# A change to a kernel

A Trainium2 kernel in raw Bass. Each change is traced through the code before it is run; then its result is given, and at the end why.

## The inputs

From the reference program:

~~~python
D_MODEL = 1024
BATCH = 1
SEQ = 1024
DEPTH = 1
POOL_WINDOWS = (2, 4, 8, 16)
N_POOL_GROUPS = len(POOL_WINDOWS)
POOL_WIDTH = D_MODEL
POOL_GROUP = POOL_WIDTH // N_POOL_GROUPS
HEAD_DIM = 64
N_Q_HEADS = D_MODEL // HEAD_DIM
N_KV_HEADS = 2
GQA_GROUP = N_Q_HEADS // N_KV_HEADS
WINDOW = 128
BLOCK = 128
ROPE_DIM = HEAD_DIM // 4
ROPE_THETA = 500000.0
Q_WIDTH = N_Q_HEADS * HEAD_DIM
KV_WIDTH = N_KV_HEADS * HEAD_DIM
D_FF = 2816
CONV_WIDTH = 3
EPS = 1e-6
IN_WIDTH = POOL_WIDTH + Q_WIDTH + 2 * KV_WIDTH + 2 * D_MODEL
DEPTH_2 = 2
CTX_LEN = 256
GRID_W = 64
Q_BLOCK = 128
ROPE_THETA_2 = 10000.0
NORM_EPS = 1e-6
N_MIXERS = 2
GQA_HEADS = 16
GQA_KV_HEADS = 4
GQA_GROUP_2 = GQA_HEADS // GQA_KV_HEADS
GQA_HEAD_DIM = 64
GQA_WIDTH = GQA_HEADS * GQA_HEAD_DIM
GQA_KV_WIDTH = GQA_KV_HEADS * GQA_HEAD_DIM
GQA_IN_COLS = 2 * GQA_KV_WIDTH + 2 * GQA_WIDTH
GQA_CTX_COLS = 2 * GQA_KV_WIDTH
MLA_HEADS = 16
MLA_NOPE = 64
MLA_ROPE = 32
MLA_V = 64
MLA_Q_LORA = 384
def setup_inputs(seed=0):
    out = dict(first_inputs(seed))
    for name, value in second_inputs(seed + 1).items():
        if name != "x":
            out[name + "_2"] = value
    return out
def setup_inputs(seed=0):
    import zlib
    import numpy as np
    out = dict(_drawn_inputs(seed))
    spreads = {}
    factors = {'b_gate': 2.956,
     'q_norm': 8.0,
     'k_norm': 8.0,
     'sinks': 8.0,
     'conv_b': 4.179,
     'ctx_2': 8.0,
     'c_ctx_2': 4.734,
     'l0_b_mod_2': 8.0,
     'l0_norm_2': 8.0,
     'l0_q_norm_2': 8.0,
     'l0_k_norm_2': 8.0,
     'l1_b_mod_2': 8.0,
     'l1_norm_2': 8.0,
     'l1_kv_a_norm_2': 8.0,
     'l1_q_a_norm_2': 8.0,
     'l1_w_q_b_2': 5.495,
     'l1_q_norm_2': 8.0,
     'l1_k_nope_norm_2': 8.0,
     'l1_k_rope_norm_2': 8.0}
    for name, (base, spread) in spreads.items():
        noise = np.random.default_rng([zlib.crc32(name.encode()), seed]).standard_normal(out[name].shape)
        drawn = base * np.exp(spread * noise) if base else spread * noise
        out[name] = __import__('jax').numpy.asarray(drawn.astype(out[name].dtype))
    for name, factor in factors.items():
        out[name] = (out[name] * factor).astype(out[name].dtype)
    return out
~~~

## The kernel

This version passes the check below. Parts that the changes do not touch are left out, as marked.

~~~python
from contextlib import ExitStack
import numpy as np
import concourse.bass as bass
from concourse import mybir
F32 = mybir.dt.float32
R32 = mybir.dt.float32r
I32 = mybir.dt.int32
ALU = mybir.AluOpType
ACT = mybir.ActivationFunctionType
AX = mybir.AxisListType
P = 128
D = 1024
KT = D // P
S = 1024
CTX = 256
N = S + CTX
C = 512
DFF = 2816
FT = DFF // P
EPS = 1e-6
# ... lines 21 to 24 left out
LN_EXP = "natural_log_exp_and_others"
CHUNKS_X = [(0, C), (C, C)]
CHUNKS_ALL = [(0, C), (C, C), (S, CTX)]
# ... lines 28 to 47 left out
for _g, (_f0, _nf) in enumerate(FFN_GROUPS):
# ... lines 49 to 56 stand in the diff
class Stream:
    def __init__(self, spec, p0, u0):
        self.name, self.array, self.first, self.panels, self.cols, upp = spec
        self.units_of = {"kv": [2, 8], "l0_v": [10, 0], "l1_a": [2, 2, 2, 3, 3, 3], "l1_knv": [0] * 4, "l1_qg": [4, 2] * 8}.get(self.name) or [upp] * self.panels
        self.upp = upp
        self.p0, self.u0 = p0, u0
        self.units = sum(self.units_of)
# ... lines 64 to 69 left out
STREAM = {s.name: s for s in STREAMS}
# ... lines 71 to 74 left out
EVAC_CREDIT = 4
def mixed_program(nc, A, out):
    ctx = ExitStack()
    with ctx:
        def sem(name):
            return ctx.enter_context(nc.semaphore(name))
        def dram(name, shape):
            return nc.dram_tensor(name, shape, F32, kind="Internal").ap()
        class Scope:
            def __init__(self):
                self.stack = ExitStack()
            def sb(self, name, shape, dt=F32, side="left"):
                return self.stack.enter_context(nc.sbuf_tensor(name, shape, dt, side=side))
            def close(self):
                self.stack.close()
# ... lines 90 to 94 left out
        MOD = base.sb("MOD", [P, 48, 2])
        MOD_A = [base.sb(f"MOD_A{l}", [P, KT, 2]) for l in range(2)]
        ident = base.sb("ident", [P, P], R32)
        ident_f = base.sb("ident_f", [P, P])
        ones = base.sb("ones", [P, P], R32)
        blocks = base.sb("blocks", [P, P], R32)
        zero = base.sb("zero", [P, 1])
# ... lines 102 to 104 left out
        PD = [ctx.enter_context(nc.psum_tensor(f"PD{b}", [P, C], F32)) for b in range(2)]
        BANK = [PB[0][:, :], PB[1][:, :], PB[2][:, :], PMX[:, 0:C], PMX[:, C:2 * C], PMX[:, 2 * C:3 * C]]
        SIDE = [PD[0][:, :], PD[1][:, :]]
        def vec(name, k=0, rows=P):
            at = VEC_AT[name] + k
            return VEC[0:rows, at:at + 1]
        gate_d = dram("gate_d", (KT, P, N))
# ... lines 112 to 118 left out
        units_done = sem("units_done")
        unit_evac = sem("unit_evac")
# ... lines 121 to 124 left out
        def end_phase(eng, name, wait=True):
            k = ended[name] = ended.get(name, 0) + 1
            eng.drain().then_inc(pe_phase_end if name == "pe" else phase_end, 1)
            if wait:
                wait_phase(eng, k, name != "pe")
        def wait_phase(eng, k, on_pe=True):
            eng.wait_ge(phase_end, 3 * k)
            if on_pe:
                eng.wait_ge(pe_phase_end, k)
        def pairs(eng, count, body, peel=False):
            if peel:
                body(0, False)
            if count > 1 + peel:
                with eng.Fori(int(peel), count - 1) as i:
                    body(i, False)
            body(count - 1, True)
# ... lines 141 to 149 left out
        def split_panel(pool, st, s, pair, used, idx):
            pool.wait_ge(w_loaded[s], pair * 16 + 16)
            if used is not None:
                pool.wait_ge(units_done, used)
            z = zero[:, 0:1].to_broadcast([P, st.cols])
            pool.tensor_tensor(w_hi[s][:, 0:st.cols], w_stage[s][:, 0:st.cols], z, ALU.add).then_inc(w_hi_done, 1)
# ... lines 156 to 170 stand in the diff
                if beside is not None:
                    beside(i)
                load_next(sp, st, i, last)
            pairs(sp, st.panels // 2, body)
        def split3(pe, ps, wh, wl, xh, xl, first, last):
            pe.matmul(ps, wh, xh, start=first, stop=False)
            pe.matmul(ps, wh, xl, start=False, stop=False)
# ... lines 178 to 184 stand in the diff
                return split3(pe, BANK[bank][:, 0:n], w_hi[s][:, w], w_lo[s][:, w], HH[:, k, o:o + n], HL[:, k, o:o + n],
                              k == 0, k == kt - 1)
            def together():
                for s in range(2):
                    pe.wait_ge(w_split, SPLIT_CREDIT + st.p0 + s + 1)
                pe.wait_ge(unit_evac, EVAC_CREDIT + st.u0)
                for k in range(kt):
# ... lines 192 to 197 stand in the diff
                        for k in range(kt):
# ... lines 199 to 205 stand in the diff
                    if u % 2 == 0:
# ... lines 207 to 221 left out
            def body(i, last):
# ... lines 223 to 225 left out
                for s in range(2):
                    pe.wait_ge(w_split, i * 2 + (SPLIT_CREDIT + st.p0 + s + 1))
                    for c, (o, n) in enumerate(chunks):
                        u = s * len(chunks) + c
                        unit_begin(pe, i * st.upp * 2 + (st.u0 + u), banks)
                        for k in range(kt):
# ... lines 232 to 237 stand in the diff
            pairs(pe, st.panels // 2, body, peel=first is not None)
# ... lines 239 to 245 stand in the diff
                    dve.wait_ge(units_done, i * U + (st.u0 + u + 1))
                    x = (X if to is None else to)[:, bass.ds(i * 2 + s, 1), o:o + n].rearrange("p o n -> p (o n)")
                    ps = BANK[u % banks][:, 0:n]
                    if gate is None:
                        dve.tensor_tensor(x, ps, x, ALU.add).then_inc(unit_evac, 1)
                    else:
                        dve.scalar_tensor_tensor(out=x, in0=ps, scalar=gate(i * 2 + s, c), in1=x, op0=ALU.mult,
# ... lines 253 to 258 stand in the diff
        setup.close()
# ... lines 260 to 312 left out
        norm_sems = [sem(f"norm_{x}") for x in ("squares", "sum", "rsqrt", "scaled", "hi", "lo")]
        norms_before = [0, 0]
        class Norm:
# ... lines 316 to 369 left out
            def ready(self, pe):
                return lambda c, k: pe.wait_ge(self.lo, self.j0 + c * self.kt + k + 1)
            def dve(self, dve):
                for ci, (o, n) in enumerate(self.chunks):
                    dve.wait_ge(self.rs, 2 * (self.c0 + ci) + 2)
                    def low(k):
                        j = ci * self.kt + k
                        dve.wait_ge(self.hi, self.j0 + j + 1)
                        dve.scalar_tensor_tensor(out=self.HL[:, k, o:o + n], in0=self.T[j % 2][:, 0:n],
                                                 scalar=self.shift(k, ci), in1=self.HH[:, k, o:o + n].bitcast(F32),
                                                 op0=ALU.add, op1=ALU.subtract).then_inc(self.lo, 1)
                    for k in range(self.kt):
# ... lines 382 to 384 left out
                        elif self.j0:
                            dve.wait_ge(self.lo, self.j0)
                        dve.scalar_tensor_tensor(out=self.T[j % 2][:, 0:n], in0=self.src[:, self.first + k, o:o + n],
                                                 scalar=self.gain(k, ci), in1=self.RS[ci % 2][:, 0:n],
                                                 op0=ALU.mult, op1=ALU.mult).then_inc(self.t, 1)
# ... lines 390 to 395 stand in the diff
        HH = h1.sb("h1_hi", [P, KT, S], R32, "right")
        HL = h1.sb("h1_lo", [P, KT, S], R32, "right")
# ... lines 398 to 409 left out
        UP, SA, SB = [pool_scope.sb(f"pool_{x}", [P, PAD + S]) for x in ("u", "sa", "sb")]
# ... lines 411 to 494 left out
            def __init__(self, name, scope):
                def two(what, dt=F32):
                    return [scope.sb(f"{name}_{what}{b}", [P, C], dt) for b in range(2)]
                self.ZG, self.SQ, self.RS = two("zg"), two("sq"), two("rs")
                self.QH, self.QL = two("qh", R32), two("ql", R32)
                self.ZS, self.T1 = scope.sb(f"{name}_zs", [P, C]), scope.sb(f"{name}_t1", [P, C])
        head_sems = [sem(f"heads_{x}") for x in ("squares", "mean", "rsqrt", "link", "split", "stored0", "stored1")]
# ... lines 502 to 561 left out
        def body_units(st, chunks, per_panel=1):
            return [(s, m, c, o, n) for s in range(2) for m in range(per_panel) for c, (o, n) in enumerate(chunks)]
        def lagged(eng, st, U, begin, finish, finish_first=False):
# ... lines 565 to 574 left out
        def heads_act(act, hd, st, chunks, banks, per_panel=1):
# ... lines 576 to 583 left out
        def heads_dve(dve, hd, st, chunks, per_panel=1):
# ... lines 585 to 587 left out
            def body(i, last):
                for u in range(U):
                    hd.dve_finish(dve, i * U + (EVAC_CREDIT + st.u0 + u + 1), i * U + u, u % 2, units[u][3], units[u][4],
                                  i * (U // 2) + u // 2)
            pairs(dve, st.panels // 2, body)
        def heads_pe(pe, hd, st, chunks, banks, HH, HL, kt=KT, per_panel=1, width=P, ready=None):
# ... lines 594 to 609 left out
        def heads_sp(sp, hd, st, chunks, stores, per_panel=1):
            units = body_units(st, chunks, per_panel)
            U = len(units)
            def body(i, last):
                load_next(sp, st, i, last)
                for u, (s, m, c, o, n) in enumerate(units):
                    rows, hi, lo = stores(i, s, m, o, n)
                    hd.sp_store(sp, i * U + u, u % 2, hi, lo, rows, n)
# ... lines 618 to 622 left out
            def __init__(self, name, scope, width):
                self.width = width
                self.VH = [scope.sb(f"{name}_hi{b}", [P, width], R32) for b in range(2)]
                self.VL = [scope.sb(f"{name}_lo{b}", [P, width], R32) for b in range(2)]
                self.hi, self.stored = sem(f"{name}_hi"), [sem(f"{name}_stored{b}") for b in range(2)]
# ... lines 628 to 642 left out
            def act(self, act, st, panels, tiles, u_first, banks):
                for j, _ in enumerate(self.units(tiles, panels)):
                    act.wait_ge(units_done, st.u0 + u_first + j + 1)
                    if j >= 2:
                        act.wait_ge(self.stored[j % 2], 32 * (j // 2))
                    act.activation(self.VH[j % 2][:, :], BANK[(u_first + j) % banks][:, 0:self.width], ACT.Copy).then_inc(self.hi, 1)
            def dve(self, dve, st, panels, tiles, u_first, banks):
                for j, _ in enumerate(self.units(tiles, panels)):
                    dve.wait_ge(self.hi, j + 1)
                    dve.tensor_tensor(self.VL[j % 2][:, :], BANK[(u_first + j) % banks][:, 0:self.width],
                                      self.VH[j % 2][:, :].bitcast(F32), ALU.subtract).then_inc(unit_evac, 1)
# ... lines 654 to 775 left out
        swa.close()
# ... lines 777 to 782 stand in the diff
        a1_q = [sem(f"swa_q_loaded{q}") for q in range(2)]
        x_back = sem("x_back")
# ... lines 785 to 1155 left out
        class MixSplit:
            def __init__(self, name, scope, src, n):
                self.src, self.n = src, n
                self.H = scope.sb(f"{name}_hi", [P, KT, n], R32)
                self.L = scope.sb(f"{name}_lo", [P, KT, n], R32)
                self.hi, self.lo = sem(f"{name}_hi_done"), sem(f"{name}_lo_done")
            def act(self, act):
                for k in range(KT):
                    act.activation(self.H[:, k, :], self.src[:, k, 0:self.n], ACT.Copy).then_inc(self.hi, 1)
            def dve(self, dve):
                for k in range(KT):
# ... lines 1167 to 1174 stand in the diff
        out1 = Scope()
        split1 = MixSplit("mix1", out1, MIX, S)
        out1.close()
        mix1.close()
# ... lines 1179 to 1199 stand in the diff
            conds_sp(sp, cond_s)
            ring_sp(sp, STREAM["out"], lambda i: mods_sp(sp, i, mod_w))
# ... lines 1202 to 1207 stand in the diff
            dve.wait_ge(x_back, 16 * KT)
            add_residual(dve, STREAM["out"], CHUNKS_X, 4, beside=mods_beside(dve, 0))
        def ffn_sp(sp):
            for g in range(len(FFN_GROUPS)):
                ring_sp(sp, STREAM[f"up{g}"])
                ring_sp(sp, STREAM[f"down{g}"], (lambda i: mods_sp(sp, i + (4 * g + 4), mod_w)) if g < MODS_IN else None)
# ... lines 1214 to 1222 stand in the diff
                st = STREAM[f"up{g}"]
                act.wait_ge(unit_evac, EVAC_CREDIT + st.u0)
                with act.Fori(0, nf) as i:
                    for u in range(4):
                        s, c = divmod(u, 2)
                        act.wait_ge(units_done, i * 4 + (st.u0 + u + 1))
                        if c == 0:
                            act.wait_ge(conv_step, i * 6 + (6 * f0 + 3 * s + 3))
                        act.activation(CU[s][:, 2 + c * C:2 + c * C + C], BANK[u], ACT.Copy).then_inc(unit_evac, 1)
# ... lines 1232 to 1237 stand in the diff
            dve.sem_inc(conv_step, CR_CONV)
            dve.sem_inc(hidden, CR_HID)
            for g, (f0, nf) in enumerate(FFN_GROUPS):
                st = STREAM[f"up{g}"]
                with dve.Fori(0, nf) as i:
# ... lines 1243 to 1258 left out
                    dve.tensor_tensor(h, CY[0][:, :], CY[1][:, :], ALU.mult).then_inc(hidden, 1)
                    dve.wait_ge(hidden, i * 3 + (3 * f0 + CR_HID + 1))
# ... lines 1261 to 1285 stand in the diff
                    load_next(sp, self.st, i, last)
                    for u in range(self.U):
# ... lines 1288 to 1298 stand in the diff
            return ([scope.sb(f"{name}_k{a}{q}", [kr[a], N], R32, side) for a in range(2)],
                    [scope.sb(f"{name}_q{a}{q}", [qr[a], nq], R32, side) for a in range(2)],
                    [scope.sb(f"{name}_v{a}{q}", [P, N // P, P], R32, side) for a in range(2)])
        class Attention:
            LAG = 3
            def __init__(self, name, scope, chunks, keys, scale, layout, mix, first):
# ... lines 1305 to 1360 left out
                def body(i, last):
                    for k in range(self.LAG, self.SB + self.LAG):
                        if k < self.SB or not last:
                            step(i + k // self.SB, k % self.SB, last)
                        finish(i, k - self.LAG)
# ... lines 1366 to 1417 left out
            def pe(self, pe):
# ... lines 1419 to 1422 left out
                SB, NC = self.SB, self.NC
# ... lines 1424 to 1483 left out
            def act(self, act):
# ... lines 1485 to 1487 left out
                SB, NC = self.SB, self.NC
# ... lines 1489 to 1519 left out
            def low(self, eng, i, k):
                n = self.chunks[self.steps[k][1]][1]
                eng.wait_ge(self.hi, i * self.SB + (k + 1))
                eng.tensor_tensor(self.PL[k % 4][:, 0:n], self.PF[k % 4][:, 0:n], self.PH[k % 4][:, 0:n].bitcast(F32),
                                  ALU.subtract).then_inc(self.lo_dve if self.dve_lo(k) else self.lo_pool, 1)
            def pool(self, pool):
                pool.sem_inc(self.lo_pool, self.n_pool)
                def body(i, last):
                    for k in range(self.SB):
                        if not self.dve_lo(k):
                            self.low(pool, i, k)
                pairs(pool, HEADS // 2, body)
            def dve(self, dve):
                SB, NC, R = self.SB, self.NC, 2 * self.NT
# ... lines 1534 to 1566 left out
                def step(i, k, last):
# ... lines 1568 to 1571 left out
                                diag(i, c, g, tile)
# ... lines 1573 to 1590 stand in the diff
        MASK_GQA = [r ^ 16 for r in range(32)]
        heads_q0 = Heads(24, hb0, P, 64, vec("l0_q_gain"), blocks[:, :], TAB0, MASK_GQA)
        heads_k0 = Heads(6, hb0, P, 64, vec("l0_k_gain"), blocks[:, :], TAB0, MASK_GQA)
# ... lines 1594 to 1610 stand in the diff
            dve.wait_ge(tables_loaded, 32)
# ... lines 1612 to 1642 left out
        MIX0 = mix0.sb("MIX0", [P, KT, N], side="right")
        tmp = Scope()
# ... lines 1645 to 1647 left out
        tmp = Scope()
        mod_w0 = [tmp.sb(f"mod_w0{s}", [P, 1024])[:, :] for s in range(2)]
        cond_s0 = [tmp.sb(f"cond_s0{j}", [P, 1024])[:, :] for j in range(2)]
        split_l0 = MixSplit("mix_l0", tmp, MIX0, N)
        tmp.close()
        mix0.close()
        def l0out_sp(sp):
            st = STREAM["l0_out"]
            conds_sp(sp, cond_s0)
            def body(i, last):
                mods_sp(sp, i * 2 + 16, mod_w0)
                load_next(sp, st, i, last)
                mods_sp(sp, i * 2 + 17, mod_w0)
            pairs(sp, st.panels // 2, body)
# ... lines 1662 to 1679 stand in the diff
        EH = lora.sb("l1_hi", [P, KT, N], R32)
        EL = lora.sb("l1_lo", [P, KT, N], R32)
        QAH, QAL = [lora.sb(f"qa_{x}", [P, 3, S], R32) for x in ("hi", "lo")]
# ... lines 1683 to 1691 stand in the diff
        lat = Scope()
        TAB1 = [lat.sb(f"l1_table{t}", [P, N], side="right") for t in range(2)]
# ... lines 1694 to 1700 stand in the diff
        tmp = Scope()
        norm_qa = Norm("norm_qa", tmp, CHUNKS_X, lambda k, c: vec("l1_qa_gain", k), no_shift, QAH, QAL, RAW, 0, 3, 3 * P, 2)
        tmp.close()
        tmp = Scope()
# ... lines 1705 to 1708 left out
        tmp = Scope()
# ... lines 1710 to 1763 left out
        def park_sp(sp):
            for k in range(KT):
                sp.dma_start(x_d[k], X[:, k, 0:S]).then_inc(x_parked, 16)
        def l1a_sp(sp):
            st = STREAM["l1_a"]
# ... lines 1769 to 1774 stand in the diff
                load_panel(sp, st, idx)
        L1A_UNITS = [(s, c) for s in range(6) for c in range(2 if s < 3 else 3)]
        def l1a_pe(pe):
# ... lines 1778 to 1785 left out
            pe.wait_ge(unit_evac, EVAC_CREDIT + st.u0)
            ready = l1norm.ready(pe)
            for c in range(2):
# ... lines 1789 to 1794 stand in the diff
                s, c = L1A_UNITS[u]
# ... lines 1796 to 1807 left out
        def l1a_act(act):
# ... lines 1809 to 1822 left out
            act.wait_ge(unit_evac, EVAC_CREDIT + st.u0 + 12)
            norm_kv.act(act)
# ... lines 1825 to 1830 stand in the diff
            norm_qa.dve(dve)
# ... lines 1832 to 2094 left out
            def body(i, last):
                for u in range(4):
                    o, n = CHUNKS_X[u % 2]
                    heads_ql.dve_finish(dve, i * 6 + (EVAC_CREDIT + st.u0 + u + 1), i * 4 + u, u % 2, o, n, i * 2 + u // 2)
# ... lines 2099 to 2102 left out
        tmp = Scope()
        mla = Attention("mla", tmp, CHUNKS_X, (range(NT), range(NT)), 96 ** -0.5, "mla", MIX1, mla_first)
        tmp.close()
        tmp = Scope()
# ... lines 2107 to 2129 left out
        def _(sp):
# ... lines 2131 to 2142 left out
            swa_sp(sp)
# ... lines 2144 to 2152 stand in the diff
            l0k_sp(sp)
# ... lines 2154 to 2159 left out
            end_phase(sp, "sp")
# ... lines 2161 to 2167 stand in the diff
            end_phase(sp, "sp")
# ... lines 2169 to 2174 left out
        def _(act):
# ... lines 2176 to 2185 left out
            end_phase(act, "act")
# ... lines 2187 to 2196 stand in the diff
            l0k_act(act)
# ... lines 2198 to 2211 stand in the diff
# ... lines 2212 to 2218 left out
        def _(dve):
# ... lines 2220 to 2233 left out
# ... lines 2234 to 2240 stand in the diff
            end_phase(dve, "dve")
# ... lines 2242 to 2250 left out
            end_phase(dve, "dve")
# ... lines 2252 to 2258 stand in the diff
            end_phase(dve, "dve")
# ... lines 2260 to 2267 left out
        def _(pe):
# ... lines 2269 to 2272 left out
            end_phase(pe, "pe", wait=False)
            heads_pe(pe, heads_q1, STREAM["q"], CHUNKS_X, 4, HH, HL)
            end_phase(pe, "pe", wait=False)
            kv1_pe(pe)
# ... lines 2277 to 2289 stand in the diff
            l0k_pe(pe)
# ... lines 2291 to 2304 stand in the diff
            end_phase(pe, "pe", wait=False)
# ... lines 2306 to 2311 left out
        def _(pool):
            setup_pool(pool)
            for name in ("u", "pool", "q", "kv"):
# ... lines 2315 to 2327 stand in the diff
def _panels(w, width, kt=None):
# ... lines 2329 to 2334 left out
def _axial(rot):
# ... lines 2336 to 2342 left out
    ones, zeros = np.ones((rot, CTX)), np.zeros((rot, CTX))
# ... lines 2344 to 2395 left out
    down = a["w_down"][0]
# ... lines 2397 to 2440 left out
~~~

## The check

Each version is built for the chip and then run in the instruction-level simulator with its race detector on. The run must end, and the outputs must be finite and agree with the reference within bounds. A version can fail by a data race, a semaphore race, a deadlock, NaN or inf, wrong values, a read of memory that it has not written, or a refusal by the build. The simulator fills memory that was never written with NaN and refuses most reads of bytes that still belong to an earlier tile. The race detector takes semaphore waits and drains, with what follows from them, as order. Queue order serves between TensorE's matmuls and transposes, except in the row-tile case below; on another engine it does not order a compute instruction's write after an earlier compute instruction's read, whatever the distance. It also counts as data races, when nothing orders them, two engines on one PSUM bank and 32-partition quadrant, reads included; two matmuls from different row tiles of one tiling mode into one bank and quadrant; and two Pool instructions in which different Q7 cores both read or both write the same 16 partitions, the cores being counted from each operand's start partition. A wait on an engine's compute instruction covers its earlier compute instructions. Most reads of SBUF or PSUM bytes last written under another tensor's name are refused, padding included.

## Change 1, to the kernel above

~~~diff
--- before.py
+++ after.py
@@ -49,8 +49,9 @@
     PLAN.append((f"up{_g}", "w_up", 2 * _f0, 2 * _nf, 1024, 2))
     PLAN.append((f"down{_g}", "w_down" if _nf == 6 else "w_down_last", 8 * _g if _nf == 6 else 0, 8, _nf * P, 2))
 PLAN += [
+    ("l0_g1", "l0_w_g", 0, 4, 1024, 3),
     ("l0_q", "l0_w_q", 0, 8, 1024, 3), ("l0_k", "l0_w_k", 0, 2, 1024, 3), ("l0_v", "l0_w_v", 0, 2, 1024, None),
-    ("l0_g", "l0_w_g", 0, 8, 1024, 3), ("l0_out", "l0_w_o", 0, 8, 1024, 3),
+    ("l0_g2", "l0_w_g", 4, 4, 1024, 3), ("l0_out", "l0_w_o", 0, 8, 1024, 3),
     ("l1_a", "l1_w_a", 0, 6, 1024, None), ("l1_knv", "l1_w_knv", 0, 4, 1024, None), ("l1_qg", "l1_w_qg", 0, 16, 1024, None),
     ("l1_out", "l1_w_o", 0, 8, 1024, 2),
 ]
@@ -156,15 +157,23 @@
             pool.wait_ge(w_hi_done, idx + (st.p0 + 1))
             pool.tensor_tensor(w_lo[s][:, 0:st.cols], w_stage[s][:, 0:st.cols],
                                w_hi[s][:, 0:st.cols].bitcast(F32), ALU.subtract).then_inc(w_split, 1)
-        def split_stream(pool, st):
+        def split_stream(pool, st, norm=None):
+            if norm is not None:
+                norm.pool_begin(pool)
             def body(i, last):
                 for s in range(2):
+                    if last and s and norm is not None:
+                        for x in range(norm.nch - 1):
+                            norm.pool_add(pool, i, s, x)
                     if not last:
                         split_panel(pool, st, s, i + (st.p0 // 2 + 1), i * (2 * st.upp) + (st.u0 + (s + 1) * st.upp),
                                     i * 2 + 2 + s)
                     elif st.next is not None:
                         done = st.u0 + sum(st.units_of[:st.panels - 1 + s])
                         split_panel(pool, st.next, s, st.next.p0 // 2, done, s)
+                    if norm is not None:
+                        for x in range(norm.nch - 1 if last and s else 0, norm.nch):
+                            norm.pool_add(pool, i, s, x)
             pairs(pool, st.panels // 2, body)
         def ring_sp(sp, st, beside=None):
             def body(i, last):
@@ -178,7 +187,7 @@
             return pe.matmul(ps, wl, xh, start=False, stop=last)
         def unit_begin(pe, n, bank_lag):
             pe.wait_ge(unit_evac, n + (EVAC_CREDIT + 1 - bank_lag))
-        def project(pe, st, chunks, HH, HL, banks, kt=KT, ready=None, beside=None, first=None):
+        def project(pe, st, chunks, HH, HL, banks, kt=KT, ready=None, beside=None, first=None, sums=None, tail=None):
             def product(s, c, k, bank):
                 o, n = chunks[c]
                 w = slice(k * P, (k + 1) * P)
@@ -192,6 +201,9 @@
                     ready(0, k)
                     for s in range(2):
                         mm = product(s, 0, k, s * len(chunks))
+                    for c in range(1, len(chunks)):
+                        if sums is not None and k == 3 * c:
+                            sums(c)
                 mm.then_inc(units_done, 1)
                 for s in range(2):
                     for c in range(1, len(chunks)):
@@ -199,7 +211,7 @@
                             if s == 0:
                                 ready(c, k)
                             mm = product(s, c, k, s * len(chunks) + c)
-                        mm.then_inc(units_done, 1 + s)
+                        mm.then_inc(units_done, 2 if s and c == 1 else 1)
             def last_k_after():
                 held = 3 if kt == 6 else 4
                 for u in range(4):
@@ -232,6 +244,8 @@
                             if ready is not None and s == 0:
                                 ready(c, k)
                             mm = product(s, c, k, u % banks)
+                            if tail is not None and last and (u, k) == tail:
+                                sums(0)
                         mm.then_inc(units_done, 1)
                 if beside is not None:
                     beside(i)
@@ -239,7 +253,7 @@
         def add_residual(dve, st, chunks, banks, gate=None, beside=None, to=None):
             U = 2 * len(chunks)
             dve.wait_ge(unit_evac, EVAC_CREDIT + st.u0)
-            with dve.Fori(0, st.panels // 2) as i:
+            def body(i, last):
                 for u in range(U):
                     s, c = divmod(u, len(chunks))
                     o, n = chunks[c]
@@ -253,6 +267,7 @@
                                                  op1=ALU.add).then_inc(unit_evac, 1)
                     if beside is not None:
                         beside(i, u)
+            pairs(dve, st.panels // 2, body)
         setup = Scope()
         const_f = setup.sb("const_f", [P, 384])
         const_ready = sem("const_ready")
@@ -390,6 +405,93 @@
                         if k:
                             low(k - 1)
                     low(self.kt - 1)
+        ahead_sems = [sem(f"ahead_{x}") for x in ("squares", "added", "sums", "rsqrt", "scaled", "hi", "lo")]
+        ahead_before = [0, 0, 1]
+        class NormAhead:
+            def __init__(self, st, chunks, gain, shift, T):
+                self.st, self.chunks, self.gain, self.shift = st, chunks, gain, shift
+                self.order = [2, 0, 1] if len(chunks) > st.upp else list(range(len(chunks)))
+                self.nch = len(chunks)
+                self.T = T
+                self.sq, self.acc, self.sum, self.rs, self.t, self.hi, self.lo = ahead_sems
+                self.j0, self.c0, self.a0 = ahead_before
+                ahead_before[0] += KT * len(chunks)
+                ahead_before[1] += len(chunks)
+                ahead_before[2] += KT * len(chunks) + 1
+            def into(self, HH, HL):
+                self.HH, self.HL = HH, HL
+            def act_squares(self, act):
+                U, upp = 2 * self.nch, self.st.upp
+                def square(i, u):
+                    s, c = u // self.nch, self.order[u % self.nch]
+                    o, n = self.chunks[c]
+                    if c < upp:
+                        act.wait_ge(unit_evac, i * (2 * upp) + (EVAC_CREDIT + self.st.u0 + s * upp + c + 1))
+                    act.wait_ge(self.acc, i * U + (self.a0 + u))
+                    act.activation(SQ[u % 2][:, 0:n], X[:, bass.ds(i * 2 + s, 1), o:o + n].rearrange("p o n -> p (o n)"),
+                                   ACT.Square).then_inc(self.sq, 1)
+                def body(i, last):
+                    for u in range(U):
+                        if last and u == U - 1:
+                            act.preload_act_table_set(LN_EXP)
+                            self.act_rsqrt(act, 0)
+                        square(i, u)
+                pairs(act, KT // 2, body)
+            def pool_begin(self, pool):
+                if self.a0 == 1:
+                    pool.sem_inc(self.acc, 1)
+                pool.wait_ge(units_done, self.st.u0)
+                pool.memset(ACC[:, :], 0.0).then_inc(self.acc, 1)
+            def pool_add(self, pool, i, s, x):
+                U = 2 * self.nch
+                u, c = s * self.nch + x, self.order[x]
+                o, n = self.chunks[c]
+                pool.wait_ge(self.sq, i * U + (self.j0 + u + 1))
+                pool.wait_ge(self.acc, i * U + (self.a0 + u + 1))
+                pool.tensor_tensor(ACC[:, o:o + n], ACC[:, o:o + n], SQ[u % 2][:, 0:n], ALU.add).then_inc(self.acc, 1)
+            def pe_sum(self, pe, c):
+                o, n = self.chunks[c]
+                if c == 2:
+                    pe.wait_ge(self.rs, 2 * self.c0 + 2)
+                pe.wait_ge(self.acc, self.a0 + 1 + (KT - 1) * self.nch + self.order.index(c) + 1)
+                pe.matmul(SIDE[c % 2][:, 0:n], ones[:, :].bitcast(F32), ACC[:, o:o + n], start=True, stop=True).then_inc(self.sum, 1)
+            def act_rsqrt(self, act, c):
+                o, n = self.chunks[c]
+                r = ACC[:, o:o + n]
+                act.wait_ge(self.sum, self.c0 + c + 1)
+                act.activation(r, SIDE[c % 2][:, 0:n], ACT.Ln, bias=EPS, scale=1.0 / D).then_inc(self.rs, 1)
+                act.wait_ge(self.rs, 2 * (self.c0 + c) + 1)
+                act.activation(r, r, ACT.Exp, scale=-0.5).then_inc(self.rs, 1)
+            def act(self, act):
+                act.preload_act_table_set(LN_EXP)
+                for c, (o, n) in enumerate(self.chunks):
+                    for k in range(KT):
+                        j = self.j0 + c * KT + k
+                        act.wait_ge(self.t, j + 1)
+                        act.activation(self.HH[:, k, o:o + n], self.T[k % 2][:, 0:n], ACT.Identity,
+                                       bias=self.shift(k, c)).then_inc(self.hi, 1)
+                        if k == 6 and c + 1 < len(self.chunks):
+                            self.act_rsqrt(act, c + 1)
+            def ready(self, pe):
+                return lambda c, k: pe.wait_ge(self.lo, self.j0 + c * KT + k + 1)
+            def dve(self, dve):
+                for c, (o, n) in enumerate(self.chunks):
+                    dve.wait_ge(self.rs, 2 * (self.c0 + c) + 2)
+                    def low(k):
+                        j = self.j0 + c * KT + k
+                        dve.wait_ge(self.hi, j + 1)
+                        dve.scalar_tensor_tensor(out=self.HL[:, k, o:o + n], in0=self.T[k % 2][:, 0:n],
+                                                 scalar=self.shift(k, c), in1=self.HH[:, k, o:o + n].bitcast(F32),
+                                                 op0=ALU.add, op1=ALU.subtract).then_inc(self.lo, 1)
+                    for k in range(KT):
+                        j = self.j0 + c * KT + k
+                        if j >= 2:
+                            dve.wait_ge(self.lo, j - 1)
+                        dve.scalar_tensor_tensor(out=self.T[k % 2][:, 0:n], in0=X[:, k, o:o + n], scalar=self.gain(k, c),
+                                                 in1=ACC[:, o:o + n], op0=ALU.mult, op1=ALU.mult).then_inc(self.t, 1)
+                        if k:
+                            low(k - 1)
+                    low(KT - 1)
         mix1 = Scope()
         MIX = mix1.sb("MIX", [P, KT, S])
         h1 = Scope()
@@ -777,6 +879,8 @@
         h1.close()
         x_scope = Scope()
         X = x_scope.sb("X", [P, KT, N], side="right")
+        ACC = x_scope.sb("norm_acc", [P, N], side="right")
+        SQ = [x_scope.sb(f"norm_sq{b}", [P, C], side="right") for b in range(2)]
         a1 = {x: sem("swa_" + x) for x in (
             "masks", "const", "kv", "max", "masked", "link", "mlink", "tlink", "diag", "bcast", "row", "scores", "exp", "hi",
             "lo", "pv", "den", "rden", "fin", "gate_link", "gate", "gated")}
@@ -1167,8 +1271,9 @@
                     dve.wait_ge(self.hi, k + 1)
                     dve.tensor_tensor(self.L[:, k, :], self.src[:, k, 0:self.n], self.H[:, k, :].bitcast(F32),
                                       ALU.subtract).then_inc(self.lo, 1)
-            def pe(self, pe, st, chunks, banks):
-                project(pe, st, chunks, self.H, self.L, banks, ready=lambda c, k: pe.wait_ge(self.lo, k + 1))
+            def pe(self, pe, st, chunks, banks, sums=None, tail=None):
+                project(pe, st, chunks, self.H, self.L, banks, ready=lambda c, k: pe.wait_ge(self.lo, k + 1),
+                        sums=sums, tail=tail)
         mods = Scope()
         mod_w = [mods.sb(f"mod_w{s}", [P, 1024], side="right")[:, :] for s in range(2)]
         cond_s = [mods.sb(f"cond_s{j}", [P, 1024], side="right")[:, :] for j in range(2)]
@@ -1179,21 +1284,28 @@
         ffn = Scope()
         FH = ffn.sb("ffn_hi", [P, KT, S], R32)
         FL = ffn.sb("ffn_lo", [P, KT, S], R32)
-        n2 = Scope()
-        norm2 = Norm("norm2", n2, CHUNKS_X, lambda k, c: vec("ffn_norm", k), lambda k, c: zero[:, :], FH, FL, X)
-        n2.close()
         HIDH = ffn.sb("hidden_hi", [P, 6, S], R32)
         HIDL = ffn.sb("hidden_lo", [P, 6, S], R32)
         CU = [ffn.sb(f"conv_in{s}", [P, 2 + S]) for s in range(2)]
         CY = [ffn.sb(f"conv_out{s}", [P, S]) for s in range(2)]
+        norm2 = NormAhead(STREAM["out"], CHUNKS_X, lambda k, c: vec("ffn_norm", k), lambda k, c: zero[:, :],
+                          [CY[b][:, 0:C] for b in range(2)])
+        norm2.into(FH, FL)
         MODS_IN = len(FFN_GROUPS) - 1
         conv_pad, conv_step, silu_done, hidden = sem("conv_pad"), sem("conv_step"), sem("silu_done"), sem("hidden")
         CR_CONV, CR_HID = 6, 3
         ffn.close()
         mods.close()
+        def modulated(l):
+            return (lambda k, c: MOD_A[l][:, k, c // 2:c // 2 + 1],
+                    lambda k, c: MOD[:, 24 * l + k, c // 2:c // 2 + 1])
+        n0 = Scope()
+        T0 = [n0.sb(f"l0norm_t{b}", [P, C], side="right")[:, :] for b in range(2)]
+        l0norm = NormAhead(STREAM[f"down{MODS_IN}"], CHUNKS_ALL, *modulated(0), T0)
+        n0.close()
         def mods_beside(dve, m0):
             def beside(i, u):
-                if u % 2:
+                if u % 2 == 0:
                     mods_dve(dve, i + m0, u // 2, mod_w, cond_s)
             return beside
         def out_sp(sp):
@@ -1202,6 +1314,7 @@
         def out_act(act):
             split1.act(act)
             conds_act(act, cond_s, 1)
+            norm2.act_squares(act)
         def out_dve(dve):
             split1.dve(dve)
             dve.wait_ge(cond_ready, 2)
@@ -1214,9 +1327,10 @@
         def ffn_pe(pe):
             for g, (f0, nf) in enumerate(FFN_GROUPS):
                 project(pe, STREAM[f"up{g}"], CHUNKS_X, FH, FL, 4, ready=norm2.ready(pe) if g == 0 else None,
-                        first="together" if g == 0 else None)
+                        first="together" if g == 0 else None, sums=lambda c: norm2.pe_sum(pe, c))
                 project(pe, STREAM[f"down{g}"], CHUNKS_X, HIDH, HIDL, 4, kt=nf,
                         ready=lambda c, k: pe.wait_ge(hidden, CR_HID + 3 * (f0 + k + 1)), first="last_k_after")
+            l0norm.pe_sum(pe, 0)
         def ffn_act(act):
             act.wait_ge(conv_pad, 2)
             for g, (f0, nf) in enumerate(FFN_GROUPS):
@@ -1232,6 +1346,7 @@
                         if u == 2:
                             act.wait_ge(conv_step, i * 6 + (6 * f0 + CR_CONV + 3))
                             act.activation(CY[0][:, :], CY[0][:, :], ACT.Silu).then_inc(silu_done, 1)
+            l0norm.act_squares(act)
         def ffn_dve(dve):
             for s in range(2):
                 dve.memset(CU[s][:, 0:2], 0.0).then_inc(conv_pad, 1)
@@ -1261,25 +1376,33 @@
                     dve.tensor_tensor(CY[1][:, :], CY[0][:, :], CY[1][:, :], ALU.mult).then_inc(hidden, 1)
                     dve.wait_ge(hidden, i * 3 + (3 * f0 + CR_HID + 2))
                     dve.tensor_tensor(l, CY[1][:, :], h.bitcast(F32), ALU.subtract).then_inc(hidden, 1)
+                if g == MODS_IN:
+                    mods_finish(dve, 0)
                 add_residual(dve, STREAM[f"down{g}"], CHUNKS_X, 4, beside=mods_beside(dve, 4 * g + 4) if g < MODS_IN else None)
-            mods_finish(dve, 0)
+        gate_stored = [sem(f"gate_stored{u}") for u in range(6)]
         class SiluGates:
             def __init__(self, name, scope, st, chunks, banks):
                 self.st, self.chunks, self.banks = st, chunks, banks
                 self.U = 2 * len(chunks)
+                self.before = st.first // 2 * 16
                 self.G = [scope.sb(f"{name}{u}", [P, C]) for u in range(self.U)]
-                self.stored = [sem(f"{name}_stored{u}") for u in range(self.U)]
-            def pe(self, pe, HH, HL):
+                self.stored = gate_stored
+            def pe(self, pe, HH, HL, norm=None):
                 pe.wait_ge(unit_evac, EVAC_CREDIT + self.st.u0)
-                project(pe, self.st, self.chunks, HH, HL, self.banks)
+                if norm is None:
+                    project(pe, self.st, self.chunks, HH, HL, self.banks)
+                else:
+                    project(pe, self.st, self.chunks, HH, HL, self.banks, ready=norm.ready(pe), first="together",
+                            sums=lambda c: norm.pe_sum(pe, c))
             def act(self, act):
-                for u in range(self.U):
-                    act.sem_inc(self.stored[u], 16)
+                if not self.before:
+                    for u in range(self.U):
+                        act.sem_inc(self.stored[u], 16)
                 with act.Fori(0, self.st.panels // 2) as i:
                     for u in range(self.U):
                         n = self.chunks[u % len(self.chunks)][1]
                         act.wait_ge(units_done, i * self.U + (self.st.u0 + u + 1))
-                        act.wait_ge(self.stored[u], i * 16 + 16)
+                        act.wait_ge(self.stored[u], i * 16 + (self.before + 16))
                         act.activation(self.G[u][:, 0:n], BANK[u % self.banks][:, 0:n], ACT.Silu).then_inc(unit_evac, 1)
             def sp(self, sp):
                 def body(i, last):
@@ -1288,11 +1411,11 @@
                         s, c = divmod(u, len(self.chunks))
                         o, n = self.chunks[c]
                         sp.wait_ge(unit_evac, i * self.U + (EVAC_CREDIT + self.st.u0 + u + 1))
-                        sp.dma_start(gate_d[bass.ds(i * 2 + s, 1), :, o:o + n].rearrange("o p n -> (o p) n"),
+                        sp.dma_start(gate_d[bass.ds(i * 2 + (self.st.first + s), 1), :, o:o + n].rearrange("o p n -> (o p) n"),
                                      self.G[u][:, 0:n]).then_inc(self.stored[u], 16)
                 pairs(sp, self.st.panels // 2, body)
                 for u in range(self.U):
-                    sp.wait_ge(self.stored[u], 16 * (self.st.panels // 2 + 1))
+                    sp.wait_ge(self.stored[u], self.before + 16 * (self.st.panels // 2 + 1))
         CR_PV2, CR_SC, CR_B, CR_E, CR_ROW2, CR_R, CR_N, CR_FIN2 = 4, 1, 2, 2, 1, 1, 2, 1
         def head_buffers(name, scope, q, layout, nq, side="left"):
             kr, qr = ((97, 96), (97, 96)) if layout == "mla" else ((P, 65), (P, 65))
@@ -1573,18 +1696,16 @@
                     if k and self.dve_lo(k - 1):
                         self.low(dve, i, k - 1)
                 self.run(dve, step, lambda i, k: final(i, k) if self.steps[k][4] else None)
-        def modulated(l):
-            return (lambda k, c: MOD_A[l][:, k, c // 2:c // 2 + 1],
-                    lambda k, c: MOD[:, 24 * l + k, c // 2:c // 2 + 1])
         early0 = Scope()
         gqa_first = head_buffers("gqa", early0, 0, "gqa", N)
         lay0 = Scope()
         LH = lay0.sb("l0_hi", [P, KT, N], R32)
         LL = lay0.sb("l0_lo", [P, KT, N], R32)
+        l0norm.into(LH, LL)
+        TAB0 = [lay0.sb(f"l0_table{t}", [P, N]) for t in range(2)]
         tmp = Scope()
-        l0norm = Norm("l0norm", tmp, CHUNKS_ALL, *modulated(0), LH, LL, X)
+        gates0 = SiluGates("l0_gate1", tmp, STREAM["l0_g1"], CHUNKS_ALL, 6)
         tmp.close()
-        TAB0 = [lay0.sb(f"l0_table{t}", [P, N]) for t in range(2)]
         tables_loaded = sem("tables_loaded")
         tmp = Scope()
         hb0 = HeadBuffers("heads0", tmp)
@@ -1594,17 +1715,18 @@
         tmp.close()
         tmp = Scope()
         values0 = Values("l0v", tmp, 256)
-        gates0 = SiluGates("l0_gate", tmp, STREAM["l0_g"], CHUNKS_ALL, 3)
+        gates1 = SiluGates("l0_gate2", tmp, STREAM["l0_g2"], CHUNKS_ALL, 6)
         tmp.close()
         lay0.close()
-        def l0q_sp(sp):
+        def tables0_sp(sp):
             for t in range(2):
                 sp.dma_start(TAB0[t][:, :], A["tables"][t, :, :]).then_inc(tables_loaded, 16)
+        def l0q_sp(sp):
             heads_sp(sp, heads_q0, STREAM["l0_q"], CHUNKS_ALL,
                      lambda i, s, m, o, n: (slice(0, P), rows_of(qh_d, i * 256 + s * P, P, o, n),
                                             rows_of(ql_d, i * 256 + s * P, P, o, n)))
         def l0q_pe(pe):
-            heads_pe(pe, heads_q0, STREAM["l0_q"], CHUNKS_ALL, 3, LH, LL, ready=l0norm.ready(pe))
+            heads_pe(pe, heads_q0, STREAM["l0_q"], CHUNKS_ALL, 3, LH, LL)
         def l0q_act(act):
             heads_act(act, heads_q0, STREAM["l0_q"], CHUNKS_ALL, 3)
         def l0q_dve(dve):
@@ -1662,18 +1784,20 @@
         def l0out_act(act):
             split_l0.act(act)
             conds_act(act, cond_s0, 2)
+            l1norm.act_squares(act)
         def l0out_dve(dve):
             split_l0.dve(dve)
             dve.wait_ge(cond_ready, 4)
             def beside(i, u):
-                if u % 3 < 2:
-                    mods_dve(dve, i * 2 + (16 + u // 3), u % 3, mod_w0, cond_s0)
+                if u < 4:
+                    mods_dve(dve, i * 2 + (16 + u // 2), u % 2, mod_w0, cond_s0)
+                if u == 4 and isinstance(i, int):
+                    mods_finish(dve, 1)
             add_residual(dve, STREAM["l0_out"], CHUNKS_ALL, 3, gate=l0_gate, beside=beside)
-            mods_finish(dve, 1)
         def l0g_sp(sp):
             gqa.load_kv(sp, 0, 0)
             gqa.load_q(sp, 0, 0)
-            gates0.sp(sp)
+            gates1.sp(sp)
         def l0_gate(n, c):
             return MOD[:, :, c // 2:c // 2 + 1][:, bass.ds(n + 16, 1), :].rearrange("p o n -> p (o n)")
         lora = Scope()
@@ -1683,9 +1807,9 @@
         KRAW, KRY, KRZ = [lora.sb(f"kr_{x}", [P, N]) for x in ("raw", "y", "z")]
         KRH = lora.sb("kr_hi", [P, N], R32)
         KRL = KRZ
-        tmp = Scope()
-        l1norm = Norm("l1norm", tmp, CHUNKS_ALL, *modulated(1), EH, EL, X)
-        tmp.close()
+        l1norm = NormAhead(STREAM["l0_out"], CHUNKS_ALL, *modulated(1),
+                           [KRY[:, b * C:b * C + C] for b in range(2)])
+        l1norm.into(EH, EL)
         x_scope.close()
         x_parked, x_unparked = sem("x_parked"), sem("x_unparked")
         x_d = dram("x_d", (KT, P, S))
@@ -1694,7 +1818,7 @@
         kva = Scope()
         KVH, KVL = [kva.sb(f"kva_{x}", [P, 2, N], R32, side="right") for x in ("hi", "lo")]
         tables1_loaded, kr_link, kr_stored = sem("tables1_loaded"), sem("kr_link"), sem("kr_stored")
-        kr_raw, kr_sq, kr_sum, kr_rs = sem("kr_raw"), sem("kr_squares"), sem("kr_sum"), sem("kr_rsqrt")
+        kr_sq, kr_sum, kr_rs = sem("kr_squares"), sem("kr_sum"), sem("kr_rsqrt")
         raw = Scope()
         RAW = raw.sb("lora_raw", [P, 5, N])
         no_shift = lambda k, c: zero[:, :]
@@ -1769,6 +1893,7 @@
             load_panel(sp, st, 2)
             load_panel(sp, st, 3)
             sp.wait_ge(x_parked, 16 * KT)
+            sp.wait_ge(l1norm.t, l1norm.j0 + 3 * KT)
             for t in range(2):
                 sp.dma_start(TAB1[t][:, :], A["tables"][2 + t, :, :]).then_inc(tables1_loaded, 16)
             for idx in range(4, 8):
@@ -1789,6 +1914,8 @@
                 for k in range(KT):
                     ready(c, k)
                     mm = [product(c, k), product(2 + c, k)]
+                    if c == 0 and k in (3, 6):
+                        l1norm.pe_sum(pe, k // 3)
                 for m in mm:
                     m.then_inc(units_done, 1)
             for u in range(4, len(L1A_UNITS)):
@@ -1825,6 +1952,7 @@
             for u in range(12, 15):
                 evac(u)
             act.wait_ge(unit_evac, EVAC_CREDIT + st.u0 + 15)
+            act.wait_ge(l1norm.lo, l1norm.j0 + 3 * KT)
             act.activation(KRY[:, :], KRAW[:, :], ACT.Square).then_inc(kr_sq, 1)
         def l1a_dve(dve):
             dve.wait_ge(x_parked, 16 * KT)
@@ -2144,9 +2272,10 @@
             end_phase(sp, "sp")
             out_sp(sp)
             end_phase(sp, "sp")
-            end_phase(sp, "sp")
             ffn_sp(sp)
             end_phase(sp, "sp")
+            tables0_sp(sp)
+            gates0.sp(sp)
             end_phase(sp, "sp")
             l0q_sp(sp)
             end_phase(sp, "sp")
@@ -2161,7 +2290,6 @@
             l0out_sp(sp)
             end_phase(sp, "sp")
             park_sp(sp)
-            end_phase(sp, "sp")
             l1a_sp(sp)
             end_phase(sp, "sp")
             knv_sp(sp)
@@ -2187,10 +2315,10 @@
             out_act(act)
             end_phase(act, "act")
             norm2.act(act)
-            end_phase(act, "act")
             ffn_act(act)
             end_phase(act, "act")
             l0norm.act(act)
+            gates0.act(act)
             end_phase(act, "act")
             l0q_act(act)
             end_phase(act, "act")
@@ -2198,14 +2326,13 @@
             end_phase(act, "act")
             l0v_act(act)
             end_phase(act, "act")
-            gates0.act(act)
+            gates1.act(act)
             end_phase(act, "act")
             gqa.act(act)
             end_phase(act, "act")
             l0out_act(act)
             end_phase(act, "act")
             l1norm.act(act)
-            end_phase(act, "act")
             l1a_act(act)
             end_phase(act, "act")
             knv_act(act)
@@ -2234,7 +2361,6 @@
             out_dve(dve)
             end_phase(dve, "dve")
             norm2.dve(dve)
-            end_phase(dve, "dve")
             ffn_dve(dve)
             end_phase(dve, "dve")
             l0norm.dve(dve)
@@ -2252,7 +2378,6 @@
             l0out_dve(dve)
             end_phase(dve, "dve")
             l1norm.dve(dve)
-            end_phase(dve, "dve")
             l1a_dve(dve)
             end_phase(dve, "dve")
             knv_dve(dve)
@@ -2277,13 +2402,11 @@
             end_phase(pe, "pe", wait=False)
             swa_pe(pe)
             end_phase(pe, "pe")
-            split1.pe(pe, STREAM["out"], CHUNKS_X, 4)
+            split1.pe(pe, STREAM["out"], CHUNKS_X, 4, lambda c: norm2.pe_sum(pe, c), (3, 5))
             end_phase(pe, "pe")
-            norm2.pe(pe)
-            end_phase(pe, "pe", wait=False)
             ffn_pe(pe)
             end_phase(pe, "pe")
-            l0norm.pe(pe)
+            gates0.pe(pe, LH, LL, l0norm)
             end_phase(pe, "pe", wait=False)
             l0q_pe(pe)
             end_phase(pe, "pe", wait=False)
@@ -2291,14 +2414,12 @@
             end_phase(pe, "pe", wait=False)
             l0v_pe(pe)
             end_phase(pe, "pe", wait=False)
-            gates0.pe(pe, LH, LL)
+            gates1.pe(pe, LH, LL)
             end_phase(pe, "pe")
             gqa.pe(pe)
             end_phase(pe, "pe")
-            split_l0.pe(pe, STREAM["l0_out"], CHUNKS_ALL, 3)
+            split_l0.pe(pe, STREAM["l0_out"], CHUNKS_ALL, 3, lambda c: l1norm.pe_sum(pe, c), (4, 5))
             end_phase(pe, "pe")
-            l1norm.pe(pe)
-            end_phase(pe, "pe", wait=False)
             l1a_pe(pe)
             end_phase(pe, "pe", wait=False)
             knv_pe(pe)
@@ -2315,13 +2436,17 @@
                 split_stream(pool, STREAM[name])
             wait_phase(pool, 5)
             swa_pool(pool)
-            for name in ("out", "up0", "down0", "up1", "down1", "up2", "down2", "up3", "down3", "l0_q", "l0_k", "l0_v", "l0_g",):
+            split_stream(pool, STREAM["out"], norm2)
+            for name in ("up0", "down0", "up1", "down1", "up2", "down2", "up3"):
                 split_stream(pool, STREAM[name])
-            wait_phase(pool, 14)
+            split_stream(pool, STREAM["down3"], l0norm)
+            for name in ("l0_g1", "l0_q", "l0_k", "l0_v", "l0_g2"):
+                split_stream(pool, STREAM[name])
+            wait_phase(pool, 13)
             gqa.pool(pool)
-            split_stream(pool, STREAM["l0_out"])
+            split_stream(pool, STREAM["l0_out"], l1norm)
             l1_pool(pool)
-            wait_phase(pool, 20)
+            wait_phase(pool, 18)
             mla.pool(pool)
             for name in ("l1_out",):
                 split_stream(pool, STREAM[name])
~~~

### Trace

1. Hunks in order.
   - PLAN: `l0_g` becomes `l0_g1` (panels 0-3, before `l0_q`) and `l0_g2` (first 4).
   - `split_stream`: optional norm adds on Pool.
   - `project`: `sums`, `tail`, and the together increments.
   - `add_residual`: `Fori` becomes `pairs`.
   - New class `NormAhead` with seven `ahead_*` semaphores, and `ACC` [P,1280] and `SQ` 2x[P,512] beside `X`.
   - `norm2` uses `CY` halves as T, `l0norm` uses `T0`, `l1norm` uses `KRY` halves.
   - Mods: beside slots move, and `mods_finish` moves earlier.
   - `SiluGates`: shared `gate_stored`, a `before` base, 6 banks.
   - `tables0_sp` moves; `l1a_*` gets waits on `l1norm.t` and `l1norm.lo`.
   - Phase lists lose the norm2 and l1norm phases; Pool waits become 13 and 18.

2. Phase counts. SP, ACT and DVE each lose one `end_phase` before pool's 14 and another before 20. This gives 13 and 18. PE loses the two `wait=False` ends. The counts agree.

3. Does `acc` count right for norm2? a0=1. `sem_inc` gives 1, the memset 2, and add j waits 2+j and leaves 3+j, so 16 adds end at 18. The next a0 is 1+16+1=18. `pe_sum(0)` waits 1+1+14+0+1=17, which is add 14, row 7 chunk 0. `pe_sum(1)` waits 18, the last add. For l0norm a0=18, order [2,0,1]: the memset gives 19, add j leaves 20+j, and chunk 0's last add is j=22, giving 42. Its wait is 18+1+21+1+1=42. The counts agree.

4. Is `SQ` overwritten early? Square j waits `acc` >= a0+j. Add j-2 leaves a0+2+(j-2)=a0+j, so the buffer is free. U is 4 or 6, so u%2 matches j%2.

5. Can the out tail deadlock? On the last trip PE reaches u=3, k=5 and waits for add 14. That needs square 14, which needs evacuation of unit 2, already finished on PE. Pool's last body for s=1 issues x=0 before `split_panel`, whose wait needs unit 3. The s=0 split needs only seven panels' units. ACT calls `act_rsqrt(0)` only before its last square. No cycle forms. For `l0_out`, tail (4,5): chunk 0 of row 7 needs unit 3, complete by then; Pool's x=1 waits on unit 4, after the tail, and the tail does not need it. For `down3` the sum comes after the whole projection and needs neither the s=1 split nor a later unit.

6. Sums inside together. With two chunks, k=3 gives `sums(1)`; with three, k=6 gives `sums(2)`. ACT asks for rsqrt(1) after its k=6 of chunk 0, while PE at k=3 needs only `lo` 4. `pe_sum(2)` reuses SIDE[0] after `rs` >= 2*c0+2, so the Ln read is over and no bank conflict arises. l1a calls `k // 3` = 1, 2, the same chunks.

7. `units_done` in together, three chunks: 1 after (0,0), then 2, 3, then (1,1) adds 2 to reach 5, then 6. With two chunks: 1, 2, 4. All six units fit in six banks, so PE needs no evacuation before ACT leaves `l0norm.act`. On the second pair `unit_begin` lag 6 requires unit u of the first pair evacuated. Going to three banks in `l0_q`, the wait for unit 0 covers all but the last two units of g1, past the last users of banks 0-2 (units 6 to 8); gates1 first waits for everything evacuated.

8. Does `ACC` survive between uses? The in-place Ln and Exp write a chunk after its sum. Pool's remaining adds hit another chunk. The l0norm memset waits `units_done` >= down3.u0; up0's first units waited on every `lo`, which follows the DVE reads of `ACC`. The chain orders it. The same holds for l1norm through g1.

9. T buffers. DVE write j waits `lo` >= j-1, set by low(j-2), which itself waited on ACT's read. After norm2, `ffn_dve` uses `CY` without a phase end. The conv lines are left out, but ACT's evacuation of the second chunk follows PE's `ready(1, 7)`, meaning `lo`=16. After l1norm, ACT's Square into `KRY` now waits `lo` for all 24. That wait closes the DVE reads.

10. `x_scope` memory reused in l1. `TAB1` lies over `X`; SP waits `x_parked` and `l1norm.t` >= j0+24, and `t` comes from the op that reads X and ACC. ACT reaches `l1a_act` only after its last `t` wait, so its writes follow the DVE reads too. Pool's last `SQ` read precedes `pe_sum(2)`, which precedes the first `units_done`.

11. Is `T0` hit by left-side buffers, since `n0` is closed before `lay0` opens? In the gates0 phase the left side holds early0 30720, LH+LL 81920, TAB0 10240 and G 12288: 135168 plus base. Taking the weight buffers as 24576 and a few KiB of constants gives about 163000. The right side is 40960+5120+4096+4096=54272. The sum, near 217500, is below the heads phase at 147456+50176 plus the same base, about 225000, which the allocator does see. FFN comes to 131088+66560 plus base, also about 225000. The passing heads phase already needs more than 212992 under this base estimate, so the limit or base cannot be fixed from the printed lines. The base and limit lines are left out, so the exact margin cannot be formed. The two new peaks nearly match, which leaves space a residual risk.

12. Gates semaphores. g1: 16 initial plus 2x16 = 48, awaited 48. g2: before = 4//2*16 = 32, ACT waits 48 then 64, and the final wait is 80. DRAM index `st.first + s` covers rows 4-7. Only g1 performs the `sem_inc`.

13. Mods. DVE now takes halves at u=0 and u=2. SP issues `mods_sp(i)` before `load_next(i)`, so no dependence on a later unit. In `l0_out`, u=2 needs `mods_sp(2i+17)`, behind `load_next(i)`, whose split is already needed by PE's pair i. `mods_finish(0)` comes after m=15 in down2. `mods_finish(1)` runs once, since only the peeled last trip has an int i, after u=3 there, with m=23.

14. Operands. The sum matmul has both inputs fp32 and at most 512 columns into one bank, legal. Pool touches only SBUF, as the Trainium skill's PSUM page demands. `bias=EPS` as a float depends on the builder, and the old Norm body is left out. `kr_raw` loses its semaphore; its uses, if any, are in omitted lines.

15. Forecast: no cycle, race or count error appears in the printed lines. The riskiest new access is ACT's Square into `KRY` and the `TAB1` load over `X` without the phase barrier, closed by the waits on `l1norm.lo` and `l1norm.t`. What remains is the space total and the omitted lines. A pass is expected.

Verdict before the run: it passes the check (chance of passing: 75 in 100).

### Result

The version passed the check. It also gave the right result on a Trainium2 chip.

## Why change 1 passed

A near version read memory that it had not written, or went out of bounds:

~~~text
RuntimeError: Attempt to read data for sbuf tensor MIX (id: 22) accessed memory that's potentially conflicting with
  - ffn_hi (line 88, 
~~~

From that version to this one (the hunks that bear on the fault; 6 others are left out):

~~~diff
--- before.py
+++ after.py
@@ -409,6 +409,6 @@
         ahead_before = [0, 0, 1]
         class NormAhead:
-            def __init__(self, st, chunks, gain, shift, SQ, T):
-                self.st, self.chunks, self.gain, self.shift, self.SQ = st, chunks, gain, shift, SQ
+            def __init__(self, st, chunks, gain, shift, T):
+                self.st, self.chunks, self.gain, self.shift = st, chunks, gain, shift
                 self.order = [2, 0, 1] if len(chunks) > st.upp else list(range(len(chunks)))
                 self.nch = len(chunks)
@@ -429,5 +429,5 @@
                         act.wait_ge(unit_evac, i * (2 * upp) + (EVAC_CREDIT + self.st.u0 + s * upp + c + 1))
                     act.wait_ge(self.acc, i * U + (self.a0 + u))
-                    act.activation(self.SQ[u % 2][:, 0:n], X[:, bass.ds(i * 2 + s, 1), o:o + n].rearrange("p o n -> p (o n)"),
+                    act.activation(SQ[u % 2][:, 0:n], X[:, bass.ds(i * 2 + s, 1), o:o + n].rearrange("p o n -> p (o n)"),
                                    ACT.Square).then_inc(self.sq, 1)
                 def body(i, last):
@@ -449,5 +449,5 @@
                 pool.wait_ge(self.sq, i * U + (self.j0 + u + 1))
                 pool.wait_ge(self.acc, i * U + (self.a0 + u + 1))
-                pool.tensor_tensor(ACC[:, o:o + n], ACC[:, o:o + n], self.SQ[u % 2][:, 0:n], ALU.add).then_inc(self.acc, 1)
+                pool.tensor_tensor(ACC[:, o:o + n], ACC[:, o:o + n], SQ[u % 2][:, 0:n], ALU.add).then_inc(self.acc, 1)
             def pe_sum(self, pe, c):
                 o, n = self.chunks[c]
@@ -881,4 +881,5 @@
         X = x_scope.sb("X", [P, KT, N], side="right")
         ACC = x_scope.sb("norm_acc", [P, N], side="right")
+        SQ = [x_scope.sb(f"norm_sq{b}", [P, C], side="right") for b in range(2)]
         a1 = {x: sem("swa_" + x) for x in (
             "masks", "const", "kv", "max", "masked", "link", "mlink", "tlink", "diag", "bcast", "row", "scores", "exp", "hi",
@@ -1284,12 +1285,11 @@
         FH = ffn.sb("ffn_hi", [P, KT, S], R32)
         FL = ffn.sb("ffn_lo", [P, KT, S], R32)
-        T2 = [ffn.sb(f"norm2_t{b}", [P, C])[:, :] for b in range(2)]
-        norm2 = NormAhead(STREAM["out"], CHUNKS_X, lambda k, c: vec("ffn_norm", k), lambda k, c: zero[:, :],
-                          [MIX[:, b, 0:C] for b in range(2)], T2)
-        norm2.into(FH, FL)
         HIDH = ffn.sb("hidden_hi", [P, 6, S], R32)
         HIDL = ffn.sb("hidden_lo", [P, 6, S], R32)
         CU = [ffn.sb(f"conv_in{s}", [P, 2 + S]) for s in range(2)]
         CY = [ffn.sb(f"conv_out{s}", [P, S]) for s in range(2)]
+        norm2 = NormAhead(STREAM["out"], CHUNKS_X, lambda k, c: vec("ffn_norm", k), lambda k, c: zero[:, :],
+                          [CY[b][:, 0:C] for b in range(2)])
+        norm2.into(FH, FL)
         MODS_IN = len(FFN_GROUPS) - 1
         conv_pad, conv_step, silu_done, hidden = sem("conv_pad"), sem("conv_step"), sem("silu_done"), sem("hidden")
~~~

The weakest place is the scratch for the squares, because Pool reads it late. In `split_stream` the last add for `out` comes after `split_panel`, which waits on `units_done` for all 16 units of the stream. `end_phase` counts only SP, ACT, DVE and PE, so it does not hold `norm2.act` for Pool. Chunk 0 can be normalised after `pe_sum(0)`, whose count 17 needs add 14 but not add 15. ACT may therefore write `ffn_hi` while Pool has still to read square 15.

The line that keeps this right is `SQ = [x_scope.sb(f"norm_sq{b}", [P, C], side="right") for b in range(2)]`: its bytes stay allocated beside `X` until `x_scope.close()`, so no FFN tensor lies over them.

The near version passed `[MIX[:, b, 0:C] for b in range(2)]` as `SQ`. `mix1.close()` had released `MIX` before `ffn` was allocated, and the message names a read of `MIX` against `ffn_hi`. Pool's last `tensor_tensor` is the likely reader and `norm2.act` the likely writer; the message names neither instruction. The deciding rule, that most reads of bytes last written under another tensor's name are refused, comes from the check and the message.

The trace in hindsight. The forecast was right, but no step reached the place where the near version broke. Step 4 decided the reuse of `SQ` between squares and closed it correctly: square j waits for add j-2. It did not ask which later tensor could own those bytes while Pool still had add 15 to read. Step 15 called the `KRY` square and the `TAB1` load the riskiest; those were closed by sound waits, yet the near fault lay elsewhere. The counts 17, 18 and 42, the gate counts 48 and 80, and the byte sums 135168, 54272, 147456 and 131088 recount. Step 11 rested on an estimated base and left-out lines; the build settles that the space fits. The result also settles the doubts in step 14 about `bias=EPS` and `kr_raw`.

To carry over. When scratch is shared with an engine that the phase barrier does not count, follow that engine's last read past the barrier and check which tensor allocated in a later scope may own those bytes by then.
